# A change to a kernel

A Trainium2 kernel in raw Bass for eight cores. Each change is traced through the code before it is run; then its result is given, and at the end why.

## The inputs

From the reference program:

~~~python
D_MODEL = 1024
BATCH = 8
SEQ = 4096
DEPTH = 4
N_META = 16
N_A_LAYERS = DEPTH // 2
N_B_LAYERS = DEPTH - N_A_LAYERS
RET_HEADS = 4
RET_QK_DIM = D_MODEL // RET_HEADS
RET_V_DIM = 2 * D_MODEL // RET_HEADS
RET_CHUNK = 128
RET_PROJ = 2 * RET_HEADS * RET_QK_DIM + 2 * RET_HEADS * RET_V_DIM
SWA_HEADS = 16
SWA_KV_HEADS = 4
SWA_GROUP = SWA_HEADS // SWA_KV_HEADS
SWA_HEAD_DIM = 64
SWA_WINDOW = 128
FFN_HIDDEN = -(-8 * D_MODEL // (3 * 256)) * 256
RMS_EPS = 1e-6
GN_EPS = 1e-6
kernel_name = "retnet_yoco_swa_sink_alibi_meta_trunk"
def setup_inputs(seed: int = 0) -> dict:
    key = jax.random.key(seed)
    ks = jax.random.split(key, 14)
    resid_scale = (2.0 * DEPTH) ** -0.5
    def nrm(k, shape, fan_in, scale=1.0):
        return jax.random.normal(k, shape, jnp.float32) * (scale * fan_in ** -0.5)
    def gain(k, shape):
        return 1.0 + 0.02 * jax.random.normal(k, shape, jnp.float32)
    return {
        "x": jax.random.normal(ks[0], (BATCH, SEQ, D_MODEL), jnp.float32),
        "meta_tokens": jax.random.normal(ks[1], (N_META, D_MODEL), jnp.float32),
        "mix_norm": gain(ks[2], (DEPTH, D_MODEL)),
        "ffn_norm": gain(ks[3], (DEPTH, D_MODEL)),
        "ret_w_in": nrm(ks[4], (N_A_LAYERS, D_MODEL, RET_PROJ), D_MODEL),
        "ret_w_out": nrm(ks[5], (N_A_LAYERS, RET_HEADS * RET_V_DIM, D_MODEL), RET_HEADS * RET_V_DIM, resid_scale),
        "kv_norm": gain(ks[6], (D_MODEL,)),
        "kv_w": nrm(ks[7], (D_MODEL, 2 * SWA_KV_HEADS * SWA_HEAD_DIM), D_MODEL),
        "swa_w_q": nrm(ks[8], (N_B_LAYERS, D_MODEL, SWA_HEADS * SWA_HEAD_DIM), D_MODEL),
        "swa_w_o": nrm(ks[9], (N_B_LAYERS, SWA_HEADS * SWA_HEAD_DIM, D_MODEL), SWA_HEADS * SWA_HEAD_DIM, resid_scale),
        "swa_sinks": 0.5 * jax.random.normal(ks[10], (N_B_LAYERS, SWA_HEADS), jnp.float32),
        "ffn_w_in": nrm(ks[11], (DEPTH, D_MODEL, 2 * FFN_HIDDEN), D_MODEL),
        "ffn_w_out": nrm(ks[12], (DEPTH, FFN_HIDDEN, D_MODEL), FFN_HIDDEN, resid_scale),
        "final_norm": gain(ks[13], (D_MODEL,)),
    }
~~~

## The kernel

This version passes the check below. Parts that the changes do not touch are left out, as marked.

~~~python
import contextlib
import numpy as np
import concourse.bass as bass
import concourse.mybir as mybir
from concourse.bass_utils import run_bass_kernel_spmd
F32 = mybir.dt.float32
BF16 = mybir.dt.bfloat16
AF = mybir.ActivationFunctionType
ALU = mybir.AluOpType
AX = mybir.AxisListType
D = 1024
SEQ = 4096
NMETA = 16
RH, DK, DV = 4, 256, 512
FH = 2816
NFC = FH // 128
NGRP = 8
RMS_EPS = 1e-6
GN_EPS = 1e-6
BIG = 1.0e30
SLAB = 4096
def slab_plan():
# ... lines 23 to 46 left out
PLAN = slab_plan()
SID = {k: i for i, (k, n) in enumerate(PLAN)}
SCOLS = [n for k, n in PLAN]
NSLAB = len(PLAN)
def _b_in(W, cols_list):
    K = W.shape[0] // 128
    out = np.zeros((128, SLAB), np.float32)
    o4 = out[:, : len(cols_list) * K * 128].reshape(128, len(cols_list), K, 128)
    Wr = W.reshape(K, 128, W.shape[1])
    for jj, cols in enumerate(cols_list):
        o4[:, jj] = Wr[:, :, cols].transpose(1, 0, 2)
    return out
def _a_in(W, col0, ncols):
    K = W.shape[0] // 128
    out = np.zeros((128, SLAB), np.float32)
    o3 = out[:, : K * ncols].reshape(128, K, ncols)
    o3[:] = W.reshape(K, 128, W.shape[1])[:, :, col0:col0 + ncols].transpose(1, 0, 2)
    return out
def _b_out(W, dchunks):
    NF = W.shape[0] // 128
    out = np.zeros((128, SLAB), np.float32)
    o4 = out[:, : len(dchunks) * NF * 128].reshape(128, len(dchunks), NF, 128)
    Wr = W.reshape(NF, 128, W.shape[1])
    for ii, dc in enumerate(dchunks):
        o4[:, ii] = Wr[:, :, dc * 128:(dc + 1) * 128].transpose(1, 0, 2)
    return out
def build_slabs(ret_w_in, ret_w_out, kv_w, swa_w_q, swa_w_o, ffn_w_in, ffn_w_out):
    wsl = np.zeros((NSLAB, 128, SLAB), np.float32)
    ar = np.arange(128)
    a64 = np.arange(64)
    for i, (key, n) in enumerate(PLAN):
        kind, l, what, s = key
        if kind == "ret":
            Wi = ret_w_in[l]
            if what == "qk":
                c0 = s * 256
                wsl[i] = _b_in(Wi, [c0 + ar, c0 + 128 + ar, 1024 + c0 + ar, 1024 + c0 + 128 + ar])
            elif what == "v":
                wsl[i] = _a_in(Wi, 2048 + s * 512, 512)
            elif what == "g":
                wsl[i] = _a_in(Wi, 4096 + s * 512, 512)
            else:
                wsl[i] = _b_out(ret_w_out[l], [2 * s, 2 * s + 1])
        elif kind == "ffn":
            if what == "in":
                cl = []
                for pp in range(2):
                    j = 2 * s + pp
                    cl.append(j * 128 + ar)
                    cl.append(FH + j * 128 + ar)
                wsl[i] = _b_in(ffn_w_in[l], cl)
            else:
                wsl[i] = _b_out(ffn_w_out[l], [s])
        elif kind == "kv":
            if what == "k":
                wsl[i] = _b_in(kv_w, [np.concatenate([k * 64 + a64, k * 64 + a64]) for k in (2 * s, 2 * s + 1)])
            else:
                wsl[i] = _a_in(kv_w, 256, 256)
        else:
            b = l - 2
            if what == "q":
                wsl[i] = _b_in(swa_w_q[b], [(s * 2 + jj) * 128 + ar for jj in range(2)])
            else:
                wsl[i] = _b_out(swa_w_o[b], [2 * s, 2 * s + 1])
    return wsl
C_IDENT = 0
C_XS = 128
C_KS = C_XS + 512
C_MASK = C_KS + 512
C_NDM = C_MASK + 128
C_GCOL = C_NDM + 16
C_SINK = C_GCOL + 80
NCS = C_SINK + 32
C_NDW = NCS
NCW = C_NDW + 272
def ret_consts():
    hh = np.arange(RH, dtype=np.float32)
    lg = np.log1p(-np.exp2(-5.0 - hh)).astype(np.float32)
    return lg
def build_consts(mix_norm, ffn_norm, kv_norm, final_norm, swa_sinks):
    c = np.zeros((128, NCW), np.float32)
    c[:, C_IDENT:C_IDENT + 128] = np.eye(128, dtype=np.float32)
    lg = ret_consts()
    i = np.arange(128, dtype=np.float32)
    for h in range(RH):
        xs = (np.float32(DK ** -0.5) * np.exp(lg[h] * (i + 1.0))).astype(np.float32)
        ks = np.exp(-lg[h] * (i + 1.0)).astype(np.float32)
        c[:, C_XS + h * 128:C_XS + (h + 1) * 128] = xs[None, :]
        c[:, C_KS + h * 128:C_KS + (h + 1) * 128] = ks[None, :]
    s_idx = np.arange(128)[:, None]
    c_idx = np.arange(128)[None, :]
    c[:, C_MASK:C_MASK + 128] = (c_idx >= s_idx).astype(np.float32)
    r = np.arange(128)[:, None]
    cc = np.arange(256)[None, :]
    dist = 128 + r - cc
    valid = (dist >= 0) & (dist < 128)
    ndr = np.where(valid, -dist.astype(np.float32), -BIG).astype(np.float32)
    m = np.arange(16)[None, :]
    ndm = -(NMETA + r - m).astype(np.float32)
    c[:, C_NDM:C_NDM + 16] = ndm
    c[:, C_NDW:C_NDW + 16] = ndm
    c[:, C_NDW + 16:C_NDW + 272] = ndr
    gains = np.concatenate([mix_norm, ffn_norm, kv_norm[None], final_norm[None]], axis=0)
    c[:, C_GCOL:C_GCOL + 80] = gains.reshape(10, 8, 128).transpose(2, 0, 1).reshape(128, 80)
    c[:, C_SINK:C_SINK + 32] = np.broadcast_to(swa_sinks.reshape(1, 32), (128, 32))
    return c
CELL = 64
class Space:
    def __init__(self, nbytes, cell=CELL):
        self.cell = cell
        n = (nbytes + cell - 1) // cell
        self.lw = [None] * n
        self.rd = [None] * n
def _dsz(dt):
    return 2 if dt == BF16 else 4
def cells_of(ap, CELL=CELL):
# ... lines 163 to 166 left out
    free = list(dims[1:])
    if not free:
        runs = [(off, 1)]
    else:
        lstep, lcnt = free[-1]
        if lstep == 1:
            outer = free[:-1]
            blen = lcnt
        elif lstep == 0:
            outer = free[:-1]
            blen = 1
# ... lines 178 to 181 left out
        for st, ct in outer:
            if st == 0:
                continue
            starts = [s + k * st for s in starts for k in range(ct)]
            if len(starts) > 512:
# ... lines 187 to 194 left out
    for s, ln in runs:
        b0 = s * dsz
        b1 = (s + ln) * dsz
        cells.update(range(b0 // CELL, (b1 - 1) // CELL + 1))
    return cells
def hpush(h, x):
    h.append(x)
    i = len(h) - 1
    while i:
        j = (i - 1) >> 1
        if h[j] <= x:
            break
        h[i] = h[j]
        i = j
    h[i] = x
def hpop(h):
# ... lines 211 to 213 left out
    if n:
        i = 0
        while True:
            j = 2 * i + 1
            if j >= n:
                break
            if j + 1 < n and h[j + 1] < h[j]:
                j += 1
            if h[j] >= x:
# ... lines 223 to 226 left out
    return top
class Op:
    __slots__ = ("eng", "fn", "deps", "who", "inc", "embed", "dur", "prio", "lag", "waits", "end", "start")
class Prog:
    ENGS = ("PE", "ACT", "DVE", "POOL", "SP")
    LAT = {"PE": 0.23, "ACT": 0.12, "DVE": 0.12, "POOL": 0.14, "SP": 0.0}
    def __init__(self, nc, sb_bytes):
        self.nc = nc
        self.ops = []
        self.sp = {"SB": Space(sb_bytes), "PSUM": Space(16384, 2048)}
        self.dram = {}
        self.streams = {k: [] for k in self.ENGS}
        self.cnt = {}
        self.bonus = 0
        self.ninstr = 0
    def _space(self, ap):
        s = str(ap.space)
        return self.sp["PSUM" if "PSUM" in s else "SB"]
    def emit(self, eng, fn, reads=(), writes=(), dr=(), dw=(), chan=None, embed=False, dur=0.1, lag=None):
        n = len(self.ops)
        deps = set()
        racc = []
        wacc = []
        for ap in reads:
            sp = self._space(ap)
            cs = cells_of(ap, sp.cell)
            racc.append((sp, cs))
            lwl = sp.lw
            for c in cs:
                if lwl[c] is not None:
                    deps.add(lwl[c])
        for ap in writes:
            sp = self._space(ap)
            cs = cells_of(ap, sp.cell)
            wacc.append((sp, cs))
            lwl = sp.lw
            rdl = sp.rd
            for c in cs:
                if lwl[c] is not None:
                    deps.add(lwl[c])
                if rdl[c]:
                    deps.update(rdl[c])
        for k in dr:
            st = self.dram.get(k)
            if st and st["lw"] is not None:
                deps.add(st["lw"])
        for k in dw:
            st = self.dram.get(k)
            if st:
                if st["lw"] is not None:
                    deps.add(st["lw"])
                deps.update(st["rd"])
        for sp, cs in racc:
            rdl = sp.rd
            for c in cs:
                rd = rdl[c]
                if rd is None:
                    rdl[c] = {n}
                else:
                    rd.add(n)
        for sp, cs in wacc:
            lwl = sp.lw
            rdl = sp.rd
            for c in cs:
                lwl[c] = n
                rdl[c] = None
        for k in dr:
            self.dram.setdefault(k, {"lw": None, "rd": set()})["rd"].add(n)
        for k in dw:
            self.dram[k] = {"lw": n, "rd": set()}
        deps.discard(n)
        op = Op()
        op.eng = eng
        op.fn = fn
        op.deps = deps
        op.who = chan if chan is not None else eng
        op.inc = 16 if chan is not None else 1
        op.embed = embed
        op.dur = dur
        op.lag = self.LAT[eng] if lag is None else lag
        op.prio = n - self.bonus
        self.ops.append(op)
        return n
    def schedule(self):
        ops = self.ops
        N = len(ops)
        succ = [[] for _ in range(N)]
        left = [0] * N
        for i, op in enumerate(ops):
            left[i] = len(op.deps)
            for d in op.deps:
                succ[d].append(i)
        ready = [0.0] * N
        pend = {e: [] for e in self.ENGS}
# ... lines 321 to 327 left out
        for _ in range(N):
            best = None
            for e in self.ENGS:
                if avail[e]:
                    t = free[e]
                elif pend[e]:
                    t = max(free[e], pend[e][0][0])
                else:
                    continue
                if best is None or t < best[0]:
                    best = (t, e)
            t, e = best
            pe = pend[e]
            av = avail[e]
            while pe and pe[0][0] <= t:
                r, p, i = hpop(pe)
                hpush(av, (p, i))
# ... lines 345 to 371 left out
        for i in order:
# ... lines 373 to 383 left out
            for p, v in sorted(need.items(), key=lambda kv: -know_size(know, kv)):
                if wd.get(p, 0) >= v:
                    continue
                wd[p] = v
                waits.append((p, v))
                kn = know.get((p, v))
                if kn:
# ... lines 391 to 396 left out
            know[(op.who, val)] = dict(wd)
            self.streams[eng].append((op.fn, waits, op.who, op.inc, op.embed))
            self.ninstr += 1 + len(waits)
    def replay(self, eng, e, sems):
        for fn, waits, who, inc, embed in self.streams[eng]:
            ws = list(waits)
            first = ws.pop() if (embed and ws) else None
            for p, v in ws:
                e.wait_ge(sems[p], v)
            ins = fn(e)
            if first is not None:
                ins._wait_ge(sems[first[0]], first[1])
            ins.then_inc(sems[who], inc)
def know_size(know, kv):
    return sum(know.get(kv, {}).values())
class Ring:
    def __init__(self, name, off, size, nchan):
        self.name, self.off, self.size, self.nchan = name, off, size, nchan
        self.pos = 0
        self.k = 0
    def take(self, n):
        if self.pos + n > self.size:
            self.pos = 0
        o = self.off + self.pos
        self.pos += n
        c = self.k % self.nchan
        self.k += 1
        return o, c
def build_program():
    nc = bass.Bass("TRN2", target_bir_lowering=False)
    x_d = nc.dram_tensor("x", [SEQ, D], F32, kind="ExternalInput").ap()
    meta_d = nc.dram_tensor("meta", [NMETA, D], F32, kind="ExternalInput").ap()
    wsl_d = nc.dram_tensor("wsl", [NSLAB, 128, SLAB], F32, kind="ExternalInput").ap()
    cst_d = nc.dram_tensor("cst", [128, NCW], F32, kind="ExternalInput").ap()
    out_d = nc.dram_tensor("out", [SEQ, D], F32, kind="ExternalOutput").ap()
    wsc_d = nc.dram_tensor("wsc", [NSLAB, 128, SLAB], BF16, kind="Internal").ap()
    std_d = nc.dram_tensor("std", [8, 128, 1024], F32, kind="Internal").ap()
    hsp_d = nc.dram_tensor("hsp", [2, 128, 4608], F32, kind="Internal").ap()
    class _A:
        off = 0
    def alloc(nbytes):
        o = (_A.off + 63) // 64 * 64
        _A.off = o + nbytes
        return o
    W2 = 1040
    o_cst = alloc(NCS * 4)
    o_ndw = alloc(2 * 1088)
    o_identb = alloc(256)
    o_onesb = alloc(256)
    o_misc = alloc(64)
    o_h01 = alloc(8 * W2 * 4)
    o_xn = alloc(8 * W2 * 2)
    o_sqA = alloc(2 * 1024)
    o_rstd = alloc(W2 * 4)
    o_rstd2 = alloc(2048)
    o_Sf = alloc(2 * 4096)
    o_Sbf = alloc(2 * 2048)
    o_ringM = alloc(32768)
    o_t = alloc(2 * 2048)
    o_sm = alloc(8384)
    o_small = alloc(2304)
    o_RF = alloc(24576)
    o_gT = alloc(16384)
    o_ringS = alloc(8192)
    o_q = alloc(8192)
    o_KB = alloc(4 * 1312)
    o_Vt = alloc(6 * 512)
    o_Vbd = alloc(2048)
    o_pm4 = alloc(2 * 128)
    o_sqB = alloc(2 * 1024)
    o_h2 = alloc(16384)
    SB_BYTES = _A.off
    assert SB_BYTES <= 212800, SB_BYTES
    es = contextlib.ExitStack()
    with es:
        ar_t = es.enter_context(nc.sbuf_tensor("arena", [128, SB_BYTES // 4], F32))
        ps_t = es.enter_context(nc.psum_tensor("psarena", [128, 8, 512], F32))
        AR = ar_t[:, :]
        ARB = AR.bitcast(BF16)
        PSF = ps_t[:, :, :].rearrange("p a b -> p (a b)")
        PSB = PSF.bitcast(BF16)
        def f32v(off, n):
            return AR[:, off // 4: off // 4 + n]
        def b16v(off, n):
            return ARB[:, off // 2: off // 2 + n]
        def psf(bank, boff, n):
            s = bank * 512 + boff // 4
            return PSF[:, s:s + n]
        def psb(bank, boff, n):
            s = bank * 1024 + boff // 2
            return PSB[:, s:s + n]
        P = Prog(nc, SB_BYTES + 64)
        cst = f32v(o_cst, NCS)
        ident_f = cst[:, C_IDENT:C_IDENT + 128]
        xs = [cst[:, C_XS + h * 128:C_XS + (h + 1) * 128] for h in range(4)]
        ks = [cst[:, C_KS + h * 128:C_KS + (h + 1) * 128] for h in range(4)]
        maskT = cst[:, C_MASK:C_MASK + 128]
        ndm0 = cst[:, C_NDM:C_NDM + 16]
        gcol = cst[:, C_GCOL:C_GCOL + 80]
        sinks = cst[:, C_SINK:C_SINK + 32]
        ndw = [f32v(o_ndw + i * 1088, 272) for i in range(2)]
        ident_b = b16v(o_identb, 128)
        ones_b = b16v(o_onesb, 128)
        negh = f32v(o_misc, 1)
        epsr = f32v(o_misc + 4, 1)
        xin = [f32v(o_gT + i * 4096, 1024) for i in range(2)]
        ost = [f32v(o_gT + 8192 + i * 4096, 1024) for i in range(2)]
        tt2 = [f32v(o_t + i * 2048, 512) for i in range(2)]
        Sf = [f32v(o_Sf + i * 4096, 1024) for i in range(2)]
        Sbf = [b16v(o_Sbf + i * 2048, 1024) for i in range(2)]
        kz = [b16v(o_sm + i * 512, 256) for i in range(2)]
        smT = [b16v(o_sm + 1024 + i * 256, 128) for i in range(2)]
        onb = [b16v(o_sm + 1536 + i * 1024, 512) for i in range(2)]
        gated = [b16v(o_sm + 3584 + i * 1024, 512) for i in range(2)]
# ... lines 511 to 517 left out
        def kvset(okb, ovt):
            s = Part()
            s.okb, s.ovt = okb, ovt
            s.KB = [b16v(okb + k * 1312, 656) for k in range(4)]
            s.Vt = [b16v(ovt + i * 512, 256) for i in range(6)]
            return s
# ... lines 524 to 527 left out
        sm_i = [0]
        def small(n=1):
            i = sm_i[0]
            sm_i[0] = (i + 1) % 32
            return f32v(o_small + i * 64, n)
        rs16 = [f32v(o_small + (32 + i) * 64, 16) for i in range(2)]
        inv16 = [f32v(o_small + (34 + i) * 64, 16) for i in range(2)]
        h01 = [f32v(o_h01 + dc * W2 * 4, W2) for dc in range(8)]
        h01r = f32v(o_h01, 8 * W2).rearrange("p (d t) -> p d t", d=8)
        rstd01 = f32v(o_rstd, W2)
        xn01 = [b16v(o_xn + dc * W2 * 2, W2) for dc in range(8)]
        xnA = [x[:, 0:512] for x in xn01]
        xnB = [x[:, 512:1024] for x in xn01]
        sqA = [b16v(o_sqA + i * 1024, 512) for i in range(2)]
        sqB = [b16v(o_sqB + i * 1024, 512) for i in range(2)]
        hidA = [b16v(o_RF + i * 1024, 512) for i in range(22)]
        slots = []
        for s in range(3):
            p = Part()
            if s < 2:
                c0 = 16 + s * 512
                p.h = [x[:, c0:c0 + 512] for x in h01]
                p.hr = h01r[:, :, c0:c0 + 512]
                p.rstd = rstd01[:, c0:c0 + 512]
            else:
                p.h = [f32v(o_h2 + dc * 2048, 512) for dc in range(8)]
                p.hr = f32v(o_h2, 4096).rearrange("p (d t) -> p d t", d=8)
                p.rstd = f32v(o_rstd2, 512)
            p.pieces = [(0, 512)]
            slots.append(p)
        hd = Part()
        hd.h = h01
# ... lines 560 to 564 left out
        mt.pieces = [(0, 16)]
        xnp = [b16v(o_q + dc * 128, 64) for dc in range(8)]
        def nfree(ap):
            n = 1
            for st, ct in ap.ap[1:]:
                n *= ct
            return n
        def mm(out, lhsT, rhs, start, stop, skip=False):
            n = nfree(rhs)
            dur = max(n * 0.000417 + 0.003, 0.064)
            if skip:
                P.emit("PE", lambda e: e.matmul(out, lhsT=lhsT, rhs=rhs, start=start, stop=stop,
                                                skip_group_check=True), reads=[lhsT, rhs], writes=[out], dur=dur)
            else:
                P.emit("PE", lambda e: e.matmul(out, lhsT=lhsT, rhs=rhs, start=start, stop=stop),
                       reads=[lhsT, rhs], writes=[out], dur=dur)
        def tr(out, in_, ident):
            dur = 0.07 if in_.dtype == BF16 else 0.22
            P.emit("PE", lambda e: e.transpose(out, in_, ident), reads=[in_, ident], writes=[out], dur=dur)
        def act(out, in_, func, bias=None, scale=None, accum=None):
            rd = [in_]
            kw = {}
            dur = 0.17 + nfree(in_) * 0.00083
            if bias is not None:
                kw["bias"] = bias
                if not isinstance(bias, (int, float)):
                    rd.append(bias)
                    dur += 0.08
            if scale is not None:
                kw["scale"] = scale
                if not isinstance(scale, (int, float)):
                    rd.append(scale)
                    dur += 0.08
            wr = [out]
            if accum is not None:
                kw["accum_out"] = accum
                wr.append(accum)
                dur += 0.19
            P.emit("ACT", lambda e: e.activation(out, in_, func, **kw), reads=rd, writes=wr, embed=(accum is None),
                   dur=dur)
        def edur(eng, out, in0, two):
            n = nfree(out)
            if eng == "POOL":
                return 0.17 + n * 0.0019
            if out.dtype == BF16 and in0.dtype == BF16 and not two:
                return 0.16 + n * 0.00048
            return 0.12 + n * 0.0011
        def tt(eng, out, in0, in1, op):
            P.emit(eng, lambda e: e.tensor_tensor(out, in0, in1, op), reads=[in0, in1], writes=[out], embed=True,
                   dur=edur(eng, out, in0, True))
        def ts(eng, out, in0, s1, s2, op0, op1=None):
            rd = [in0] + [s for s in (s1, s2) if s is not None and not isinstance(s, (int, float))]
            dur = edur(eng, out, in0, False)
            if op1 is None:
                P.emit(eng, lambda e: e.tensor_scalar(out, in0, s1, None, op0), reads=rd, writes=[out], embed=True,
                       dur=dur)
            else:
                P.emit(eng, lambda e: e.tensor_scalar(out, in0, s1, s2, op0, op1), reads=rd, writes=[out], embed=True,
                       dur=dur)
        def stt(out, in0, scalar, in1, op0, op1):
            rd = [in0, in1] + ([] if isinstance(scalar, (int, float)) else [scalar])
            P.emit("DVE", lambda e: e.scalar_tensor_tensor(out, in0, scalar, in1, op0, op1), reads=rd, writes=[out],
                   embed=True, dur=edur("DVE", out, in0, True))
        def cp(eng, out, in_):
            if eng == "ACT":
                P.emit("ACT", lambda e: e.copy(out, in_), reads=[in_], writes=[out], embed=True,
                       dur=0.17 + nfree(in_) * 0.00083)
            else:
                P.emit(eng, lambda e: e.tensor_copy(out, in_), reads=[in_], writes=[out], embed=True,
                       dur=edur(eng, out, in_, False))
        def mset(eng, ap, val):
            P.emit(eng, lambda e: e.memset(ap, val), writes=[ap], dur=0.1 + nfree(ap) * 0.0009)
        def dma(eng, out, in_, chan, reads=(), writes=(), dr=(), dw=(), dur=2.0, extra=0.0):
            P.emit(eng, lambda e: e.dma_start(out=out, in_=in_), reads=reads, writes=writes, dr=dr, dw=dw, chan=chan,
                   dur=dur, lag=extra)
        ringM = Ring("m", o_ringM, 32768, 8)
        ringS = Ring("s", o_ringS, 8192, 6)
        converted = set()
        def ring_load(ring, key):
            sid = SID[key]
            n = SCOLS[sid]
            off, c = ring.take(2 * n)
            dst = b16v(off, n)
            if sid not in converted:
                converted.add(sid)
                dma("POOL", dst, wsl_d[sid][:, :n], "%sP%d" % (ring.name, c), writes=[dst], dur=n * 6.4 / 4096)
                dma("SP", wsc_d[sid][:, :n], dst, "%sW%d" % (ring.name, c), reads=[dst], dw=[("wsc", sid)],
                    dur=n * 3.2 / 4096)
            else:
                dma("SP", dst, wsc_d[sid][:, :n], "%sL%d" % (ring.name, c), writes=[dst], dr=[("wsc", sid)],
                    dur=n * 3.6 / 4096)
            return dst
        dma("SP", cst, cst_d[:, 0:NCS], "cst", writes=[cst])
        for i in range(2):
            dma("SP", ndw[i], cst_d[:, C_NDW:C_NDW + 272], "ndw%d" % i, writes=[ndw[i]])
        cp("DVE", ident_b, ident_f)
        mset("DVE", ones_b, 1.0)
        mset("DVE", negh, -0.5)
        mset("DVE", epsr, RMS_EPS)
        lg = ret_consts()
        gC = [float(np.exp(np.float32(lg[h]) * np.float32(128.0))) for h in range(4)]
        gM = [float(np.exp(np.float32(lg[h]) * np.float32(16.0))) for h in range(4)]
        slopes = [float(2.0 ** (-8.0 * (h + 1) / 16.0)) for h in range(16)]
        def stats_chunk(p, sq, dc, pc, bank):
            a, b = pc
            sb = sq[dc % 2][:, 0:b - a]
            act(sb, p.h[dc][:, a:b], AF.Square)
            mm(psf(bank, 0, b - a), ones_b, sb, dc == 0, dc == 7)
            if dc == 7:
                act(p.rstd[:, a:b], psf(bank, 0, b - a), AF.Ln, bias=epsr, scale=1.0 / D)
                act(p.rstd[:, a:b], p.rstd[:, a:b], AF.Exp, scale=-0.5)
        def norm(p, gi, out_list):
            for a, b in p.pieces:
                for dc in range(8):
                    stt(out_list[dc][:, a:b], p.h[dc][:, a:b], gcol[:, gi * 8 + dc:gi * 8 + dc + 1], p.rstd[:, a:b],
                        ALU.mult, ALU.mult)
        def resid(p, sq, i, pc, ps, bank):
            a, b = pc
            P.bonus = 4000
            tt("DVE", p.h[i][:, a:b], p.h[i][:, a:b], ps, ALU.add)
            stats_chunk(p, sq, i, pc, bank)
            P.bonus = 0
        class Rot:
            def __init__(self, banks):
                self.b, self.i = banks, 0
            def __call__(self):
                v = self.b[self.i % len(self.b)]
                self.i += 1
                return v
        t_i = [0]
        def ttile():
            t_i[0] += 1
            return tt2[t_i[0] % 2]
        def load_x(g, p, bufs, rot, eng):
            t0 = (g - 1) * 512
            for c in range(4):
# ... lines 701 to 704 left out
                for half in range(2):
                    b = rot()
                    for q in range(4):
                        dc = half * 4 + q
                        tr(psf(b, q * 512, 128), xi[:, dc * 128:(dc + 1) * 128], ident_f)
                    cp("ACT" if half else "DVE", p.hr[:, half * 4:half * 4 + 4, c * 128:(c + 1) * 128],
                       psf(b, 0, 512).rearrange("p (d t) -> p d t", d=4))
        def load_meta(bank):
            xi = xin[1][0:16, :]
            dma("SP", xi, meta_d[:, :], "xinm", writes=[xi], dur=1.0)
            for dc in range(8):
                tr(psf(bank, dc * 64, 16), xi[:, dc * 128:(dc + 1) * 128], ident_f[0:16, 0:16])
            cp("DVE", h01r[:, :, 0:16], psf(bank, 0, 128).rearrange("p (d t) -> p d t", d=8))
        dR = Rot([0, 1, 2])
        scan_i = [0]
        def retbufs(oqk, ov, osg, ogT, nset, W, nch, omv=None, omg=None):
            r = Part()
            r.qk = [[b16v(oqk + s * 4 * W * 2 + i * W * 2, W) for i in range(4)] for s in range(nset)]
            r.v = [[b16v(ov + (s * nch + i) * 1024, 512) for i in range(nch)] for s in range(nset)]
            r.sg = [[b16v(osg + (s * nch + i) * 1024, 512) for i in range(nch)] for s in range(nset)]
            r.gT = [b16v(ogT + i * W * 2, W) for i in range(16)]
            r.gTr = b16v(ogT, 16 * W).rearrange("p (e t) -> p e t", e=16)
            if omv is not None:
                r.vm = b16v(omv, 512)[0:16, :]
                r.sgm = b16v(omg, 512)[0:16, :]
            return r
        rbA = retbufs(o_RF, o_RF + 8192, o_RF + 16384, o_gT, 2, 512, 4)
        x0 = o_RF
        rbH = retbufs(x0, x0 + 16640, x0 + 16640 + 16384, x0 + 51456, 2, W2, 8,
                      x0 + 16640 + 32768, x0 + 16640 + 33792)
        assert x0 + 51456 + 16 * W2 * 2 <= SB_BYTES
        hidH = [b16v(o_RF + i * W2 * 2, W2) for i in range(22)]
        def scan_out(i, m, o_ps, sgt, gts):
            st6 = small(6)
            mv = small(2)
            rs = small(1)
            nmr = small(1)
            P.emit("DVE", lambda e: e.bn_stats(st6[0:m, :], o_ps), reads=[o_ps], writes=[st6], embed=True, dur=0.69)
            P.emit("DVE", lambda e: e.bn_aggr(mv[0:m, :], st6[0:m, :]), reads=[st6], writes=[mv], embed=True, dur=0.18)
            ts("POOL", rs[0:m, :], mv[0:m, 1:2], GN_EPS, 4.0, ALU.add, ALU.mult)
            tt("POOL", rs[0:m, :], rs[0:m, :], negh[0:m, :], ALU.pow)
            ts("POOL", nmr[0:m, :], mv[0:m, 0:1], rs[0:m, :], -1.0, ALU.mult, ALU.mult)
            ob = onb[i % 2][0:m, :]
            gt = gated[i % 2][0:m, :]
            act(ob, o_ps, AF.Identity, bias=nmr[0:m, :], scale=rs[0:m, :])
            tt("POOL", gt, ob, sgt, ALU.mult)
            for ec in range(4):
                tr(psb(7, ec * 2 * m, m), gt[:, ec * 128:(ec + 1) * 128], ident_b[0:m, 0:m])
            cp("DVE", gts, psb(7, 0, 4 * m).rearrange("p (e t) -> p e t", e=4))
        def retention(l, p, xn, rb, chunks, meta, first, last, banks):
            norm(p, l, xn)
            def scan(h):
                pr = h % 2
                sidx = l * 4 + h
                S2 = Sf[pr]
                psS = PSF[:, 5 * 512:7 * 512]
                qk = rb.qk[pr]
                if meta:
                    i = scan_i[0]
                    scan_i[0] += 1
                    par = i % 2
                    for dck in range(2):
                        mm(psf(3, 0, 16)[0:16, :], qk[2 + dck][:, 0:16], qk[dck][:, 0:16], dck == 0, dck == 1)
                    for dck in range(2):
                        tr(psb(3, 1024 + dck * 256, 128)[0:16, :], qk[2 + dck][:, 0:16], ident_b)
                    tt("DVE", smT[par][0:16, 0:16], psf(3, 0, 16)[0:16, :], maskT[0:16, 0:16], ALU.mult)
                    ts("DVE", kz[par][0:16, :], psb(3, 1024, 256)[0:16, :], gM[h], None, ALU.mult)
                    o_ps = psf(4, 0, 512)[0:16, :]
                    mm(o_ps, smT[par][0:16, 0:16], rb.vm, True, True)
                    for dck in range(2):
                        mm(psf(5 + dck, 0, 512), kz[par][0:16, dck * 128:(dck + 1) * 128], rb.vm, True, True)
                    cp("DVE", S2, psS)
                    scan_out(i, 16, o_ps, rb.sgm, rb.gTr[:, h * 4:h * 4 + 4, 0:16])
                elif not first:
                    dma("ACT", S2, std_d[sidx], "sfl%d" % pr, writes=[S2], dr=[("std", sidx)], dur=1.8)
                sb_i = h * 4
                cp("ACT", Sbf[sb_i % 2], S2)
                nchk = len(chunks)
                for c in range(nchk):
                    i = scan_i[0]
                    scan_i[0] += 1
                    par = i % 2
                    cc = slice(chunks[c], chunks[c] + 128)
                    q2 = [qk[0][:, cc], qk[1][:, cc]]
                    k2 = [qk[2][:, cc], qk[3][:, cc]]
                    sc = psf(3, 0, 128)
                    for dck in range(2):
                        mm(sc, k2[dck], q2[dck], dck == 0, dck == 1)
                    for dck in range(2):
                        tr(psb(3, 1024 + dck * 256, 128), k2[dck], ident_b)
                    tt("DVE", smT[par], sc, maskT, ALU.mult)
                    ts("DVE", kz[par], psb(3, 1024, 256), gC[h], None, ALU.mult)
                    o_ps = psf(4, 0, 512)
                    sb = Sbf[(sb_i + c) % 2]
                    vc = rb.v[pr][c]
                    mm(o_ps, smT[par], vc, True, False)
                    mm(o_ps, q2[0], sb[:, 0:512], False, False)
                    mm(o_ps, q2[1], sb[:, 512:1024], False, True)
                    if c < nchk - 1 or not last:
                        for dck in range(2):
                            mm(psf(5 + dck, 0, 512), kz[par][:, dck * 128:(dck + 1) * 128], vc, True, True)
                        stt(S2, S2, gC[h], psS, ALU.mult, ALU.add)
                        if c < nchk - 1:
                            cp("ACT", Sbf[(sb_i + c + 1) % 2], S2)
                        else:
                            dma("ACT", std_d[sidx], S2, "sfs%d" % pr, reads=[S2], dw=[("std", sidx)], dur=1.8)
                    scan_out(i, 128, o_ps, rb.sg[pr][c], rb.gTr[:, h * 4:h * 4 + 4, cc])
            for h in range(4):
                pr = h % 2
                slab = ring_load(ringM, ("ret", l, "qk", h)).rearrange("p (j k c) -> p j k c", j=4, k=8)
                for jj in range(4):
                    sc = (xs if jj < 2 else ks)[h]
                    for a, b in p.pieces:
                        ps = psf(dR(), 0, b - a)
                        for kc in range(8):
                            mm(ps, slab[:, jj, kc, :], xn[kc][:, a:b], kc == 0, kc == 7)
                        m = 16 if (meta and a == 0) else 0
                        if m:
                            tt("DVE", rb.qk[pr][jj][:, 0:16], ps[:, 0:16], sc[:, 0:16], ALU.mult)
                        nc_ = (b - a - m) // 128
                        tt("DVE", rb.qk[pr][jj][:, a + m:b].rearrange("p (c t) -> p c t", c=nc_),
                           ps[:, m:b - a].rearrange("p (c t) -> p c t", c=nc_),
                           sc.unsqueeze(1).to_broadcast([128, nc_, 128]), ALU.mult)
                slab = ring_load(ringM, ("ret", l, "v", h)).rearrange("p (k c) -> p k c", k=8)
                toks = ([(0, 16, rb.vm, rb.sgm)] if meta else []) + \
                    [(c0, 128, rb.v[pr][c], rb.sg[pr][c]) for c, c0 in enumerate(chunks)]
                for c0, m, vt, sgt in toks:
                    ps = psf(dR(), 0, 512)[0:m, :]
                    for kc in range(8):
                        mm(ps, xn[kc][:, c0:c0 + m], slab[:, kc, :], kc == 0, kc == 7)
                    cp("ACT", vt, ps)
                slab = ring_load(ringM, ("ret", l, "g", h)).rearrange("p (k c) -> p k c", k=8)
                for c0, m, vt, sgt in toks:
                    ps = psf(dR(), 0, 512)[0:m, :]
                    for kc in range(8):
                        mm(ps, xn[kc][:, c0:c0 + m], slab[:, kc, :], kc == 0, kc == 7)
                    t = ttile()[0:m, :]
                    act(t, ps, AF.Tanh, scale=0.5)
                    stt(sgt, t, 1.0, ps, ALU.add, ALU.mult)
                P.bonus = 600
                scan(h)
                P.bonus = 0
            for s in range(4):
                slab = ring_load(ringM, ("ret", l, "o", s)).rearrange("p (i e c) -> p i e c", i=2, e=16)
                for ii in range(2):
                    i = s * 2 + ii
                    for (a, b), bank in zip(p.pieces, banks):
                        ps = psf(dR(), 0, b - a)
                        for ec in range(16):
                            mm(ps, slab[:, ii, ec, :], rb.gT[ec][:, a:b], ec == 0, ec == 15)
                        resid(p, sqA, i, (a, b), ps, bank)
        def ffn(l, p, xn, hid, sq, banks):
            dF = Rot([0, 1, 2, 3])
            norm(p, 4 + l, xn)
            for s in range(11):
                slab = ring_load(ringM, ("ffn", l, "in", s)).rearrange("p (j k c) -> p j k c", j=4, k=8)
                for pp in range(2):
                    j = 2 * s + pp
                    for a, b in p.pieces:
                        pg = psf(dF(), 0, b - a)
                        pu = psf(dF(), 0, b - a)
                        for kc in range(8):
                            mm(pg, slab[:, 2 * pp, kc, :], xn[kc][:, a:b], kc == 0, kc == 7)
                        for kc in range(8):
                            mm(pu, slab[:, 2 * pp + 1, kc, :], xn[kc][:, a:b], kc == 0, kc == 7)
                        P.bonus = 4000
                        t = ttile()[:, 0:b - a]
                        act(t, pg, AF.Tanh, scale=0.5)
                        stt(t, t, 1.0, pg, ALU.add, ALU.mult)
                        stt(hid[j][:, a:b], t, 0.5, pu, ALU.mult, ALU.mult)
                        P.bonus = 0
            dO = Rot([0, 1, 2])
            for i in range(8):
                slab = ring_load(ringM, ("ffn", l, "out", i)).rearrange("p (f c) -> p f c", f=NFC)
                for (a, b), bank in zip(p.pieces, banks):
                    ps = psf(dO(), 0, b - a)
                    for fc in range(NFC):
                        mm(ps, slab[:, fc, :], hid[fc][:, a:b], fc == 0, fc == NFC - 1)
                    resid(p, sq, i, (a, b), ps, bank)
        def kvproj(g, p, kv, prev):
# ... lines 885 to 913 left out
            if g == 1:
                for h4 in range(4):
                    M = 16 * h4 + 16
# ... lines 917 to 963 left out
                    P.emit("DVE", lambda e, o=negm, a=s_sb[s2]: e.tensor_reduce(o, a, AX.X, ALU.max, negate=True),
                           reads=[s_sb[s2]], writes=[negm], embed=True, dur=0.44)
# ... lines 966 to 969 left out
                    cp("DVE", pT[k3][:, 128:384], psb(6, 256, 256))
# ... lines 971 to 976 left out
                        cp("DVE", pT[k3][0:64, 0:128], psb(6, 0, 128)[0:64, :])
# ... lines 978 to 992 left out
                    cp("DVE", dst, psb(6, 0, 512).rearrange("p (e t) -> p e t", e=4))
# ... lines 994 to 1015 left out
        def spill(g, p):
            k = g % 2
            dma("ACT", hsp_d[k][:, 0:4096].rearrange("p (d t) -> p d t", d=8), p.hr, "hs0", reads=p.h, dw=[("h", k)],
                dur=6.2)
            dma("ACT", hsp_d[k][:, 4096:4608], p.rstd, "hs1", reads=[p.rstd], dw=[("r", k)], dur=0.9)
        def unspill(g, p):
            k = g % 2
            dma("ACT", p.hr, hsp_d[k][:, 0:4096].rearrange("p (d t) -> p d t", d=8), "hl0", writes=p.h, dr=[("h", k)],
                dur=6.2)
            dma("ACT", p.rstd, hsp_d[k][:, 4096:4608], "hl1", writes=[p.rstd], dr=[("r", k)], dur=0.9)
# ... lines 1026 to 1030 left out
        for pc, bank in zip(hd.pieces, (4, 5, 6)):
# ... lines 1032 to 1085 left out
        for nm in sorted(names):
            sems[nm] = es.enter_context(nc.semaphore("s_" + nm))
# ... lines 1088 to 1090 left out
        def _(e):
            P.replay("SP", e, sems)
            for nm, v in final_waits:
                e.wait_ge(sems[nm], v)
        @block.tensor
        def _(e):
            P.replay("PE", e, sems)
        @block.scalar
        def _(e):
            P.replay("ACT", e, sems)
        @block.vector
        def _(e):
            P.replay("DVE", e, sems)
        @block.gpsimd
        def _(e):
            P.replay("POOL", e, sems)
    return nc, P
def make_in_maps(inputs):
    wsl = build_slabs(np.asarray(inputs["ret_w_in"], np.float32), np.asarray(inputs["ret_w_out"], np.float32),
                      np.asarray(inputs["kv_w"], np.float32), np.asarray(inputs["swa_w_q"], np.float32),
                      np.asarray(inputs["swa_w_o"], np.float32), np.asarray(inputs["ffn_w_in"], np.float32),
                      np.asarray(inputs["ffn_w_out"], np.float32))
    cst = build_consts(np.asarray(inputs["mix_norm"], np.float32), np.asarray(inputs["ffn_norm"], np.float32),
                       np.asarray(inputs["kv_norm"], np.float32), np.asarray(inputs["final_norm"], np.float32),
                       np.asarray(inputs["swa_sinks"], np.float32))
    x = np.asarray(inputs["x"], np.float32)
    meta = np.ascontiguousarray(np.asarray(inputs["meta_tokens"], np.float32))
    return [{"x": np.ascontiguousarray(x[b]), "meta": meta, "wsl": wsl, "cst": cst} for b in range(x.shape[0])]
def kernel(**inputs):
    in_maps = make_in_maps(inputs)
    nc, _ = build_program()
    res = run_bass_kernel_spmd(nc, in_maps, core_ids=list(range(8)))
    return np.stack([np.asarray(r["out"], np.float32) for r in res.results], axis=0)
~~~

## The check

Each version is built for the chip and then run in the instruction-level simulator with its race detector on. The run must end, and the outputs must be finite and agree with the reference within bounds. A version can fail by a data race, a semaphore race, a deadlock, NaN or inf, wrong values, a read of memory that it has not written, or a refusal by the build. The simulator fills memory that was never written with NaN and refuses most reads of bytes that still belong to an earlier tile.

## Change 1, to the kernel above

~~~diff
--- before.py
+++ after.py
@@ -111,8 +111,8 @@
     return wsl
 C_IDENT = 0
 C_XS = 128
-C_KS = C_XS + 512
-C_MASK = C_KS + 512
+C_KD = C_XS + 512
+C_MASK = C_KD + 16
 C_NDM = C_MASK + 128
 C_GCOL = C_NDM + 16
 C_SINK = C_GCOL + 80
@@ -132,7 +132,9 @@
         xs = (np.float32(DK ** -0.5) * np.exp(lg[h] * (i + 1.0))).astype(np.float32)
         ks = np.exp(-lg[h] * (i + 1.0)).astype(np.float32)
         c[:, C_XS + h * 128:C_XS + (h + 1) * 128] = xs[None, :]
-        c[:, C_KS + h * 128:C_KS + (h + 1) * 128] = ks[None, :]
+        c[:, C_KD + h] = ks
+        c[:, C_KD + 4 + h] = (ks * np.float32(np.exp(np.float32(lg[h]) * np.float32(128.0)))).astype(np.float32)
+        c[:, C_KD + 8 + h] = (ks * np.float32(np.exp(np.float32(lg[h]) * np.float32(16.0)))).astype(np.float32)
     s_idx = np.arange(128)[:, None]
     c_idx = np.arange(128)[None, :]
     c[:, C_MASK:C_MASK + 128] = (c_idx >= s_idx).astype(np.float32)
@@ -239,6 +241,8 @@
         self.cnt = {}
         self.bonus = 0
         self.ninstr = 0
+        self.chan_last = {}
+        self.users = {}
     def _space(self, ap):
         s = str(ap.space)
         return self.sp["PSUM" if "PSUM" in s else "SB"]
@@ -295,6 +299,16 @@
         for k in dw:
             self.dram[k] = {"lw": n, "rd": set()}
         deps.discard(n)
+        if chan is not None:
+            prev = self.chan_last.get(chan)
+            if prev is not None:
+                deps.add(prev)
+                deps.update(self.users.get(prev, ()))
+            self.chan_last[chan] = n
+            self.users[n] = []
+        for d in deps:
+            if d in self.users:
+                self.users[d].append(n)
         op = Op()
         op.eng = eng
         op.fn = fn
@@ -451,7 +465,8 @@
     o_rstd2 = alloc(2048)
     o_Sf = alloc(2 * 4096)
     o_Sbf = alloc(2 * 2048)
-    o_ringM = alloc(32768)
+    o_ringM = alloc(30592)
+    o_acc = alloc(W2 * 4)
     o_t = alloc(2 * 2048)
     o_sm = alloc(8384)
     o_small = alloc(2304)
@@ -489,7 +504,7 @@
         cst = f32v(o_cst, NCS)
         ident_f = cst[:, C_IDENT:C_IDENT + 128]
         xs = [cst[:, C_XS + h * 128:C_XS + (h + 1) * 128] for h in range(4)]
-        ks = [cst[:, C_KS + h * 128:C_KS + (h + 1) * 128] for h in range(4)]
+        kd, kdC, kdM = [[cst[:, C_KD + u * 4 + h:C_KD + u * 4 + h + 1] for h in range(4)] for u in range(3)]
         maskT = cst[:, C_MASK:C_MASK + 128]
         ndm0 = cst[:, C_NDM:C_NDM + 16]
         gcol = cst[:, C_GCOL:C_GCOL + 80]
@@ -540,6 +555,8 @@
         xnB = [x[:, 512:1024] for x in xn01]
         sqA = [b16v(o_sqA + i * 1024, 512) for i in range(2)]
         sqB = [b16v(o_sqB + i * 1024, 512) for i in range(2)]
+        sqA.append(f32v(o_acc, W2))
+        sqB.append(f32v(o_acc + 2048, 512))
         hidA = [b16v(o_RF + i * 1024, 512) for i in range(22)]
         slots = []
         for s in range(3):
@@ -637,7 +654,7 @@
         def dma(eng, out, in_, chan, reads=(), writes=(), dr=(), dw=(), dur=2.0, extra=0.0):
             P.emit(eng, lambda e: e.dma_start(out=out, in_=in_), reads=reads, writes=writes, dr=dr, dw=dw, chan=chan,
                    dur=dur, lag=extra)
-        ringM = Ring("m", o_ringM, 32768, 8)
+        ringM = Ring("m", o_ringM, 30592, 8)
         ringS = Ring("s", o_ringS, 8192, 6)
         converted = set()
         def ring_load(ring, key):
@@ -667,9 +684,16 @@
         slopes = [float(2.0 ** (-8.0 * (h + 1) / 16.0)) for h in range(16)]
         def stats_chunk(p, sq, dc, pc, bank):
             a, b = pc
-            sb = sq[dc % 2][:, 0:b - a]
-            act(sb, p.h[dc][:, a:b], AF.Square)
-            mm(psf(bank, 0, b - a), ones_b, sb, dc == 0, dc == 7)
+            n = b - a
+            sb = sq[dc % 2][:, 0:n]
+            acc = sq[2][:, a:b]
+            act(acc if dc == 0 else sb, p.h[dc][:, a:b], AF.Square)
+            if 0 < dc < 6:
+                tt("POOL", sb if dc == 5 else acc, acc, sb, ALU.add)
+            if dc == 5:
+                mm(psf(bank, 0, n), ones_b, sb, True, False)
+            elif dc > 5:
+                mm(psf(bank, 0, n), ones_b, sb, False, dc == 7)
             if dc == 7:
                 act(p.rstd[:, a:b], psf(bank, 0, b - a), AF.Ln, bias=epsr, scale=1.0 / D)
                 act(p.rstd[:, a:b], p.rstd[:, a:b], AF.Exp, scale=-0.5)
@@ -767,8 +791,8 @@
                         mm(psf(3, 0, 16)[0:16, :], qk[2 + dck][:, 0:16], qk[dck][:, 0:16], dck == 0, dck == 1)
                     for dck in range(2):
                         tr(psb(3, 1024 + dck * 256, 128)[0:16, :], qk[2 + dck][:, 0:16], ident_b)
-                    tt("DVE", smT[par][0:16, 0:16], psf(3, 0, 16)[0:16, :], maskT[0:16, 0:16], ALU.mult)
-                    ts("DVE", kz[par][0:16, :], psb(3, 1024, 256)[0:16, :], gM[h], None, ALU.mult)
+                    stt(smT[par][0:16, 0:16], psf(3, 0, 16)[0:16, :], kd[h][0:16, :], maskT[0:16, 0:16], ALU.mult, ALU.mult)
+                    ts("DVE", kz[par][0:16, :], psb(3, 1024, 256)[0:16, :], kdM[h][0:16, :], None, ALU.mult)
                     o_ps = psf(4, 0, 512)[0:16, :]
                     mm(o_ps, smT[par][0:16, 0:16], rb.vm, True, True)
                     for dck in range(2):
@@ -792,8 +816,8 @@
                         mm(sc, k2[dck], q2[dck], dck == 0, dck == 1)
                     for dck in range(2):
                         tr(psb(3, 1024 + dck * 256, 128), k2[dck], ident_b)
-                    tt("DVE", smT[par], sc, maskT, ALU.mult)
-                    ts("DVE", kz[par], psb(3, 1024, 256), gC[h], None, ALU.mult)
+                    stt(smT[par], sc, kd[h], maskT, ALU.mult, ALU.mult)
+                    ts("DVE", kz[par], psb(3, 1024, 256), kdC[h], None, ALU.mult)
                     o_ps = psf(4, 0, 512)
                     sb = Sbf[(sb_i + c) % 2]
                     vc = rb.v[pr][c]
@@ -813,18 +837,20 @@
                 pr = h % 2
                 slab = ring_load(ringM, ("ret", l, "qk", h)).rearrange("p (j k c) -> p j k c", j=4, k=8)
                 for jj in range(4):
-                    sc = (xs if jj < 2 else ks)[h]
                     for a, b in p.pieces:
                         ps = psf(dR(), 0, b - a)
                         for kc in range(8):
                             mm(ps, slab[:, jj, kc, :], xn[kc][:, a:b], kc == 0, kc == 7)
+                        if jj >= 2:
+                            cp("ACT", rb.qk[pr][jj][:, a:b], ps)
+                            continue
                         m = 16 if (meta and a == 0) else 0
                         if m:
-                            tt("DVE", rb.qk[pr][jj][:, 0:16], ps[:, 0:16], sc[:, 0:16], ALU.mult)
+                            tt("DVE", rb.qk[pr][jj][:, 0:16], ps[:, 0:16], xs[h][:, 0:16], ALU.mult)
                         nc_ = (b - a - m) // 128
                         tt("DVE", rb.qk[pr][jj][:, a + m:b].rearrange("p (c t) -> p c t", c=nc_),
                            ps[:, m:b - a].rearrange("p (c t) -> p c t", c=nc_),
-                           sc.unsqueeze(1).to_broadcast([128, nc_, 128]), ALU.mult)
+                           xs[h].unsqueeze(1).to_broadcast([128, nc_, 128]), ALU.mult)
                 slab = ring_load(ringM, ("ret", l, "v", h)).rearrange("p (k c) -> p k c", k=8)
                 toks = ([(0, 16, rb.vm, rb.sgm)] if meta else []) + \
                     [(c0, 128, rb.v[pr][c], rb.sg[pr][c]) for c, c0 in enumerate(chunks)]
~~~

### Trace

1. Hunks in order.
 - The constants: `C_KS` (512 columns) becomes `C_KD` (16 columns), and `C_MASK` and later offsets move down by 496.
 - `build_consts`: three groups of four columns, `ks`, `ks*gC` and `ks*gM`, one value per partition.
 - `Prog.__init__` and `emit`: `chan_last` and `users` add dependencies to DMAs that share a channel.
 - Allocation: `o_ringM` goes from 32768 to 30592, and `o_acc` of `W2 * 4` is new.
 - Views: `ks` goes, `kd, kdC, kdM` come.
 - `sqA[2]` and `sqB[2]` are f32 accumulators inside `o_acc`. `Ring("m", ...)` takes the new size.
 - `stats_chunk`: POOL sums squares 0 to 5, and PE runs three matmuls instead of eight.
 - `scan`, meta and chunk: `stt` with `kd[h]`, `ts` with `kdM[h]` or `kdC[h]`; bank 3.
 - Projection: k pieces go out of PSUM by an ACT copy, unscaled; q is unchanged.

2. Space, in bytes. `NCS` was 128+512+512+128+16+80+32 = 1408 columns, 5632 bytes. It is now 912 columns, 3648 bytes, a fall of 1984. The ring falls by 2176 and `o_acc` adds 1040*4 = 4160. The sum -1984 -2176 +4160 is 0. The values 3648, 30592 and 4160 are 57, 478 and 65 cells of 64 bytes, so `alloc` adds no padding. `SB_BYTES` is unchanged and the assert holds as it did.

3. Constant layout. The host writes `c[:, C_KD + h]`, `+4+h` and `+8+h`. The device reads `C_KD + u * 4 + h` for u = 0, 1, 2, which gives the same columns. Columns 12 to 15 are zeros and unread. The mask, `C_NDM`, `C_GCOL`, `C_SINK` and `C_NDW` are used through their names on both sides, and `NCW` follows. One DMA of `cst_d[:, 0:NCS]` writes every `kd` column, and `rd` in `ts` and `stt` includes the scalar, so the readers depend on it.

4. Is the scale on the right axis? `mm(sc, k2[dck], q2[dck], ...)` has k as stationary operand, so the output partition is the key token s and the column is the query. The old k carried `ks[s]` along its free axis; the new `stt(smT[par], sc, kd[h], maskT, ...)` multiplies row s by `ks[s]`. The product is the same. The transpose `psb(3, 1024 + dck*256, 128)` puts tokens on partitions, so `kdC[h]` gives `ks[s]*gC`, which was formerly ks in the data times the float `gC[h]`. For meta, rows 0 to 15 use `kd[h][0:16, :]` and `kdM[h][0:16, :]`; the old meta code used `sc[:, 0:16]`, i.e. indices 0 to 15, and `gM[h]`. They agree. `gC` still exists for `stt(S2, S2, gC[h], psS, ...)`.

5. Magnitude: for h = 0, log(31/32) is about -0.0317, so ks reaches about e^4.06 = 58. All factors are finite. Only the point of bf16 rounding moves: k is rounded unscaled, and `smT` and `kz` still round once. The relative error stays of the same kind.

6. Operand legality. `stt` reads one PSUM tensor (`sc`), one SBUF tensor and a pointer scalar; the Trainium skill (PSUM page) allows VectorE at most one PSUM tensor input and does not count pointer scalars. `ts` on the bf16 PSUM view is a read at an element-aligned address and writes SBUF. The ACT copy reads PSUM and writes bf16 SBUF. The POOL adds use only `acc` and `sb`, both in SBUF.

7. The k copy. `cp("ACT", rb.qk[pr][jj][:, a:b], ps)` covers the whole piece, so for the head the 16 meta columns at a == 0 are written as well, with no scale. The later transposes and score matmuls read exactly those columns. The removed DVE reader of the `dR` bank is replaced by an ACT reader recorded in `reads=[in_]`; PSUM tracking uses whole 2048-byte cells, so the next matmul into that bank depends on the copy. `continue` skips only the q scaling. Does any printed line still name `ks`? None outside the host function, where it is local.

8. `stats_chunk` by hand, with piece (0, 512). dc=0: ACT squares into `acc`. dc=1: ACT into sq[1], POOL acc += sq[1]. dc=2: sq[0]; dc=3: sq[1]; dc=4: sq[0], each added to `acc`. dc=5: ACT into sq[1], POOL writes sq[1] = acc + sq[1], then the matmul with start=True. dc=6: sq[0], start False. dc=7: sq[1], start False, stop True, then Ln and Exp. All eight squares enter once: six summed plus two. The write to sq[1] at dc=7 waits for the dc=5 matmul, which is in `rd` of those cells. In-place elementwise output on an identical pattern writes each element after reading it. The start at dc=5 clears the bank's bits, so nothing from before survives.

9. Could `acc` be shared by two sums at once? The old sq tiles carried no state across chunks; `acc` does, from dc 0 to 5. For the head, loops run over i outside and pieces inside, and `acc = sq[2][:, a:b]` is disjoint per piece, up to column 1040 = W2. Slot pieces (0, 512) take bytes 0 to 2048 of `o_acc` with sqA and 2048 to 4096 with sqB, so those two do not meet. `retention` and `ffn` are plain functions without a yield, so one slot's eight `resid` calls are emitted in a row. The calls in lines left out (head set-up, swa, final) cannot be checked here; nothing printed mixes two sums in one range.

10. Does a head buffer alias `o_acc`? `rbH` starts at `o_RF` and runs upward; `o_acc` lies below it, between `o_ringM` and `o_t`. No alias.

11. Ring: the largest slab is 4096 columns, 8192 bytes; three fit, with 6016 bytes left, where an ffn-out slab of 2816*2 = 5632 fits too. `take` wraps when `pos + n > size`, so no slab crosses 30592 into `o_acc`. Printed users load one slab, use it, then load the next, so three live slabs suffice. A reload depends on readers through `writes=[dst]`.

12. Channels. Each DMA now depends on the channel's previous DMA and on that DMA's recorded users. All are earlier op numbers, so no cycle arises: `users[prev]` is read before `n` is appended. The effect is more ordering: increments of one semaphore follow one another, and direct consumers precede the next increment, if they are recorded when its DMA is emitted. The first DMA of a channel has `prev` None and adds nothing. `schedule` is partly left out, but it receives only extra backward edges.

13. Partial rounding: the six-square sum is rounded to bf16 once, about 2^-9 relative, comparable with the old per-square rounding. `rstd` moves by a fraction of that.

14. Weighing. No printed line leaves bytes unordered, unwritten or wrongly scaled. The riskiest new access is the stateful `acc`, closed by the disjoint `[:, a:b]` slices and the two `o_acc` offsets; the residual risk lies in callers not printed. The forecast is a pass.

Verdict before the run: it passes the check (chance of passing: 86 in 100).

### Result

The version passed the check. It also gave the right result on a Trainium2 chip.

## Why change 1 passed

A near version failed with a semaphore race:

~~~text
SemaphoreRace: Pool (I-67370) increments semaphore 120:s_mP3 from 16 to 32 and is not ordered after SP (I-64)'s wait for it >= 16, which can be met by Pool (I-67339) (incremented it to 16) and also by this update: on hardware the wait may pass after either.
~~~

From that version to this one:

~~~diff
--- before.py
+++ after.py
@@ -242,4 +242,6 @@
         self.bonus = 0
         self.ninstr = 0
+        self.chan_last = {}
+        self.users = {}
     def _space(self, ap):
         s = str(ap.space)
@@ -298,4 +300,14 @@
             self.dram[k] = {"lw": n, "rd": set()}
         deps.discard(n)
+        if chan is not None:
+            prev = self.chan_last.get(chan)
+            if prev is not None:
+                deps.add(prev)
+                deps.update(self.users.get(prev, ()))
+            self.chan_last[chan] = n
+            self.users[n] = []
+        for d in deps:
+            if d in self.users:
+                self.users[d].append(n)
         op = Op()
         op.eng = eng
@@ -454,6 +466,6 @@
     o_Sf = alloc(2 * 4096)
     o_Sbf = alloc(2 * 2048)
-    o_ringM = alloc(30656)
-    o_acc = alloc(2 * 2048)
+    o_ringM = alloc(30592)
+    o_acc = alloc(W2 * 4)
     o_t = alloc(2 * 2048)
     o_sm = alloc(8384)
@@ -544,5 +556,5 @@
         sqA = [b16v(o_sqA + i * 1024, 512) for i in range(2)]
         sqB = [b16v(o_sqB + i * 1024, 512) for i in range(2)]
-        sqA.append(f32v(o_acc, 512))
+        sqA.append(f32v(o_acc, W2))
         sqB.append(f32v(o_acc + 2048, 512))
         hidA = [b16v(o_RF + i * 1024, 512) for i in range(22)]
@@ -643,5 +655,5 @@
             P.emit(eng, lambda e: e.dma_start(out=out, in_=in_), reads=reads, writes=writes, dr=dr, dw=dw, chan=chan,
                    dur=dur, lag=extra)
-        ringM = Ring("m", o_ringM, 30656, 8)
+        ringM = Ring("m", o_ringM, 30592, 8)
         ringS = Ring("s", o_ringS, 8192, 6)
         converted = set()
@@ -675,12 +687,8 @@
             n = b - a
             sb = sq[dc % 2][:, 0:n]
-            act(sb, p.h[dc][:, a:b], AF.Square)
-            if dc % 2 == 1 and dc < 7:
-                acc = sq[2][:, 0:n]
-                if dc == 1:
-                    tt("POOL", acc, sq[0][:, 0:n], sb, ALU.add)
-                else:
-                    tt("POOL", acc, acc, sq[0][:, 0:n], ALU.add)
-                    tt("POOL", sb if dc == 5 else acc, acc, sb, ALU.add)
+            acc = sq[2][:, a:b]
+            act(acc if dc == 0 else sb, p.h[dc][:, a:b], AF.Square)
+            if 0 < dc < 6:
+                tt("POOL", sb if dc == 5 else acc, acc, sb, ALU.add)
             if dc == 5:
                 mm(psf(bank, 0, n), ones_b, sb, True, False)
~~~

The likeliest break was the DMA semaphores. `c = self.k % self.nchan` gives `ringM` eight names, while 30592 bytes hold only three 8192-byte slabs, against four in 32768. With four full slabs, take k+8 reuses the bytes of take k, so waits for readers of those bytes also protected the name. With three, it lands elsewhere: take k+3 still waits for the readers of take k's bytes, but take k+8 can be ordered after them only indirectly, and nothing written for the semaphore itself guards reuse.

The near version, with 30656 bytes, also held only three full slabs, and lacked the bookkeeping. Its message says Pool's second increment of `s_mP3`, 16 to 32, is not ordered after SP's wait for 16. That wait is likely the `wsc_d` store's; the message names no buffer. Which indirect link was missing cannot be shown, since `schedule` is partly left out.

`deps.add(prev)` and `deps.update(self.users.get(prev, ()))` make the next DMA on a channel depend on the last one and on every consumer recorded so far. The rule, from the message: no increment may be able to satisfy an older wait unless ordered after that wait or after the increments it counted.

The near version also gave every piece the same `acc = sq[2][:, 0:n]`, while `for (a, b), bank in zip(p.pieces, banks)` runs all pieces inside each i; the head likely has several (its `pieces` line is left out). Their sums would then mix, but the failure shown is the race, not wrong values. `acc = sq[2][:, a:b]` over `W2` columns keeps them apart.

The trace in hindsight. The forecast was right. Step 12 decided it: "increments of one semaphore follow one another, and direct consumers precede the next increment" is what separates this version from the near one. It treats this as extra ordering and never asks what breaks without it; step 11 counts three slabs but does not set them against eight channel names, so the main risk went unnamed. The closing step ranks `acc` as riskiest; step 9's disjoint slices do close a likely one. Steps 9 and 12 rest partly on left-out lines (callers of `stats_chunk`, `schedule`). The pass settles the doubts about those callers and about the rounding in steps 5 and 13; the chip run gave the right result too.

To carry over. When a change resizes a ring whose DMA semaphores are reused by a fixed modulus, check that each reuse of a name is ordered after every wait on its earlier value or after the increments that wait counted, separately from the reuse of the bytes.
